# A change to a kernel

A Trainium2 kernel in raw Bass. Each change is traced through the code before it is run; then its result is given, and at the end why.

## The inputs

From the reference program:

~~~python
D_MODEL = 1024
BATCH = 1
SEQ = 256
DEPTH = 1
DEC_BATCH = 1
DEC_SEQ = 512
PAST_LEN = 128
DIFF_HEADS = 4
DIFF_HEAD_DIM = 64
DIFF_WIDTH = DIFF_HEADS * 2 * DIFF_HEAD_DIM
NA_HEADS = 8
NA_HEAD_DIM = 64
NA_WIDTH = NA_HEADS * NA_HEAD_DIM
GRID_W = 64
NA_WIN_ROWS = 8
NA_WIN_COLS = 16
NA_QCB = NA_WIN_COLS
NA_KCB = 2 * NA_WIN_COLS
NA_NCB = GRID_W // NA_QCB
GATE_WIDTH = 2 * D_MODEL
IN_SPLITS = [DIFF_WIDTH, 2 * DIFF_WIDTH, 3 * DIFF_WIDTH, 3 * DIFF_WIDTH + NA_WIDTH, 3 * DIFF_WIDTH + 2 * NA_WIDTH, 3 * DIFF_WIDTH + 3 * NA_WIDTH]
IN_WIDTH = 3 * DIFF_WIDTH + 3 * NA_WIDTH + GATE_WIDTH
T5_BUCKETS = 32
T5_MAX_DIST = 128
Q_BLOCK = 128
N_EXPERTS = 16
EXPERT_FF = 2816
CAPACITY_FACTOR = 2
EPS = 1e-6
kernel_name = "hybrid_diffattn_natten_ec_encoder"
_drawn_inputs = setup_inputs
def setup_inputs(seed: int = 0) -> dict:
    key = jax.random.key(seed)
    ks = jax.random.split(key, 24)
    f32 = jnp.float32
    def nrm(k, shape, scale):
        return scale * jax.random.normal(k, shape, f32)
    def gain(k, shape):
        return 1.0 + 0.02 * jax.random.normal(k, shape, f32)
    return {
        "x_prompt": nrm(ks[0], (BATCH, SEQ, D_MODEL), 1.0),
        "x_sample": nrm(ks[1], (DEC_BATCH, DEC_SEQ, D_MODEL), 1.0),
        "norm1_g": gain(ks[2], (DEPTH, D_MODEL)),
        "w_in": nrm(ks[3], (DEPTH, D_MODEL, IN_WIDTH), D_MODEL ** -0.5),
        "diff_q_norm": gain(ks[4], (DEPTH, DIFF_HEAD_DIM)),
        "diff_k_norm": gain(ks[5], (DEPTH, DIFF_HEAD_DIM)),
        "lambda_q1": nrm(ks[6], (DEPTH, DIFF_HEAD_DIM), 0.1),
        "lambda_k1": nrm(ks[7], (DEPTH, DIFF_HEAD_DIM), 0.1),
        "lambda_q2": nrm(ks[8], (DEPTH, DIFF_HEAD_DIM), 0.1),
        "lambda_k2": nrm(ks[9], (DEPTH, DIFF_HEAD_DIM), 0.1),
        "diff_subln_g": gain(ks[10], (DEPTH, 2 * DIFF_HEAD_DIM)),
        "rel_bias": nrm(ks[11], (T5_BUCKETS, DIFF_HEADS), 0.2),
        "na_q_norm": gain(ks[12], (DEPTH, NA_HEAD_DIM)),
        "na_k_norm": gain(ks[13], (DEPTH, NA_HEAD_DIM)),
        "na_rpb": nrm(ks[14], (DEPTH, NA_HEADS, 2 * NA_WIN_ROWS - 1, 2 * NA_WIN_COLS - 1), 0.2),
        "w_branch_diff": nrm(ks[15], (DEPTH, DIFF_WIDTH, D_MODEL), DIFF_WIDTH ** -0.5),
        "w_branch_na": nrm(ks[16], (DEPTH, NA_WIDTH, D_MODEL), NA_WIDTH ** -0.5),
        "w_out": nrm(ks[17], (DEPTH, D_MODEL, D_MODEL), D_MODEL ** -0.5),
        "norm2_g": gain(ks[18], (DEPTH, D_MODEL)),
        "w_router": nrm(ks[19], (DEPTH, D_MODEL, N_EXPERTS), D_MODEL ** -0.5),
        "w_expert_gate": nrm(ks[20], (DEPTH, N_EXPERTS, D_MODEL, EXPERT_FF), D_MODEL ** -0.5),
        "w_expert_up": nrm(ks[21], (DEPTH, N_EXPERTS, D_MODEL, EXPERT_FF), D_MODEL ** -0.5),
        "w_expert_down": nrm(ks[22], (DEPTH, N_EXPERTS, EXPERT_FF, D_MODEL), EXPERT_FF ** -0.5),
    }
def setup_inputs(seed=0):
    import zlib
    import numpy as np
    out = dict(_drawn_inputs(seed))
    spreads = {}
    factors = {'norm1_g': 2.838,
     'diff_q_norm': 4.521,
     'diff_k_norm': 3.909,
     'lambda_q1': 3.732,
     'lambda_k2': 8.0,
     'diff_subln_g': 4.205,
     'na_q_norm': 8.0,
     'na_k_norm': 8.0,
     'na_rpb': 2.69,
     'norm2_g': 3.677}
    for name, (base, spread) in spreads.items():
        noise = np.random.default_rng([zlib.crc32(name.encode()), seed]).standard_normal(out[name].shape)
        drawn = base * np.exp(spread * noise) if base else spread * noise
        out[name] = __import__('jax').numpy.asarray(drawn.astype(out[name].dtype))
    for name, factor in factors.items():
        out[name] = (out[name] * factor).astype(out[name].dtype)
    return out
~~~

## The kernel

This version passes the check below. Parts that the changes do not touch are left out, as marked.

~~~python
import math
from contextlib import ExitStack
import concourse.bass as bass
from concourse import mybir
P = 128
D = 1024
SP_, SS = 256, 512
N = SP_ + SS
NT = N // P
KD = D // P
HW = 512
FF = 2816
E = 16
HF = FF // 2
QF = FF // 4
# ... lines 16 to 18 left out
CAP = CP + CS
EPS = 1e-6
LAM0 = 0.8 - 0.6 * math.exp(0.0)
# ... lines 22 to 25 left out
WINDOWS = [0, 8, 24, 32]
# ... lines 27 to 38 left out
UNIT = 4 * 512
CHUNKS = []
for _stage, _kinds in (("pd", ("q", "k", "v")), ("pn", ("q", "k", "v")),
                       ("g", ("gate_d0", "br_d0", "gate_d1", "br_d1", "gate_n0", "br_n0", "gate_n1", "br_n1")),
                       ("o", ("out0", "out1"))):
    for _kind in _kinds:
        _at = CHUNKS[-1][2] + CHUNKS[-1][3] if CHUNKS else 0
        CHUNKS.append((_stage, _kind, _at, 1 if _kind[:2] == "br" else 2))
# ... lines 47 to 52 stand in the diff
    if _q == 2:
        XU += [("down", 0, _c) for _c in range(4)]
    XU += [("up", _q, 0), ("up", _q, 1)]
XU += [("down", 1, _c) for _c in range(4)]
# ... lines 57 to 59 left out
HR = [(0, 5), (5, 3), (8, 3)]
RAWS, SPLITS = 4, 3
def after(kind, part, c=1):
    return XU.index((kind, part, c))
# ... lines 64 to 69 left out
def use_no(kind, i):
    return [m for _, m in USES].index((kind, i))
def encoder(nc, x_prompt, x_sample, x_turned, w_in, vectors, lambdas, bias_diff, bias_prompt, bias_sample, w_branch_diff, w_branch_na,
            w_out, norm2_g, w_expert_gate, w_expert_up, w_expert_down, consts, y_prompt, y_sample):
    ctx = ExitStack()
    with ctx:
        BASE = -(-nc.sbuf_base // 64) * 64
        def at(name, off, cols, parts=P, dt=F32):
            return nc.alloc_sbuf_tensor_at(name, [parts, cols], dt, offset=BASE + 4 * off)[:, :]
        def sem(name):
            return ctx.enter_context(nc.semaphore(name))
# ... lines 81 to 90 left out
        y_tok = {"diff": at("yd", 960, NT * HW).rearrange("p (t n) -> p t n", t=NT),
                 "na": at("yn", 960 + 3072, NT * HW).rearrange("p (t n) -> p t n", t=NT)}
        hTh = at("hT_high", 7104, 6144, dt=F32R).rearrange("p (k n) -> p k n", k=KD)
        hTl = at("hT_low", 13248, 6144, dt=F32R).rearrange("p (k n) -> p k n", k=KD)
        wraw = at("w_raw", 19392, 2 * UNIT).rearrange("p (b k n) -> p b k n", b=2, k=4)
        wh = at("w_high", 23488, 2 * UNIT, dt=F32R).rearrange("p (b k n) -> p b k n", b=2, k=4)
        wl = at("w_low", 27584, 2 * UNIT, dt=F32R).rearrange("p (b k n) -> p b k n", b=2, k=4)
        qT = at("qT", 31680, 3072).rearrange("p (c n) -> p c n", c=4)
# ... lines 99 to 105 stand in the diff
        bias = at("bias", 44992, 2 * BW).rearrange("p (b n) -> p b n", b=2)
        aT = at("aT", 46784, 1024).rearrange("p (b n) -> p b n", b=2)
        s_na = at("s_na", 40896, 4 * NW).rearrange("p (b m n) -> p b m n", b=4, m=1)
        bias_w = at("bias_windows", 44992, 8 * NW).rearrange("p (b n) -> p b n", b=2)
        bias_p = [at(f"bias_prompt{i}", off, 2 * PW) for i, off in enumerate((44992, 46016, 47040, 48320))]
# ... lines 111 to 154 left out
        ss = small[:, 0:32].rearrange("p (b n) -> p b n", b=4)
        rs = small[:, 32:64].rearrange("p (b n) -> p b n", b=4)
        nss = small[:, 64:70]
        nrs = small[:, 72:78]
# ... lines 159 to 161 left out
        sm = small[:, 88:96].rearrange("p (b m) -> p b m", b=4)
        ri = small[:, 96:112].rearrange("p (b m) -> p b m", b=8)
        lam = small[:, 160:164]
# ... lines 165 to 174 left out
        PS = ctx.enter_context(nc.psum_tensor("PS", [P, 8, 512], F32))
        t_dram = nc.dram_tensor("t_dram", [N, D], F32, kind="Internal").ap()
        v_dram = nc.dram_tensor("v_dram", [SS, HW], F32, kind="Internal").ap()
        s_x = [sem(f"x_loaded{t}") for t in range(NT)]
        s_xT = [sem(f"xT_loaded{i}") for i in range(4)]
        s_cst = sem("constants_loaded")
# ... lines 181 to 188 stand in the diff
        s_lam = sem("lambda_sums_ready")
        s_lae = sem("lambda_exps_ready")
        w_loaded = [sem(f"unit_loaded{b}") for b in range(2)]
        w_high = sem("unit_high_ready")
        w_split = sem("unit_split_ready")
        w_prod = sem("unit_tile_products")
        x_loaded = [sem(f"x_unit_loaded{b}") for b in range(RAWS)]
        x_high = sem("x_unit_high_ready")
        x_split = sem("x_unit_split_ready")
        x_used = sem("x_unit_used")
        sems = {}
        def S(stage, name):
            k = f"{stage}_{name}"
            if k not in sems:
                sems[k] = sem(k)
            return sems[k]
# ... lines 205 to 207 left out
        ATT = {"diff": [(h, qt, t0, nt) for h in range(4) for (t0, nt) in GROUPS for qt in range(nt)],
               "na": [(h, qt, t0, 2) for (t0, nt) in GROUPS for h in range(8) for qt in range(nt)]}
        def bias_of(br, h, t0, qt):
            if br == "diff":
                return bias[:, h % 2, 384 - 128 * qt:]
            if t0 == 0:
                return bias_p[h // 2][:, PW * (h % 2) + 128 - 128 * qt:]
            return bias_w[:, h % 2, NW * qt:]
# ... lines 216 to 220 left out
        def product_done(eng, chunk, t):
            eng.wait_ge(w_prod, NT * (chunk[2] + chunk[3] - 1) + t + 1)
        OUT = UNITS - 4
        def out_done(eng, t, c):
# ... lines 225 to 230 stand in the diff
            return DT[XU[w][2]][1] * D if XU[w][0] == "down" else 4 * QF
        block = ctx.enter_context(nc.Block())
        @block.sync
        def _(sp):
            def src_of(stage, kind, u):
# ... lines 236 to 241 left out
                return w_in[{"pd": 0, "pn": 3}[stage] + "qkv".index(kind), u]
            def load_unit(n, src):
                sp.dma_start(wraw[:, n % 2], src.rearrange("p (k c) -> p k c", k=4)).then_inc(w_loaded[n % 2], 16)
            for u in range(2):
                for i in (2 * u, 2 * u + 1):
                    sp.dma_start(xT[:, 2 * i:2 * i + 2, :], x_turned[:, 2 * i:2 * i + 2, :]).then_inc(s_xT[i], 16)
                load_unit(u, src_of("pd", "q", u))
            for t in range(NT):
                sp.dma_start(xv[:, t, :], xsrc(x_prompt, x_sample, t)).then_inc(s_x[t], 16)
            for stage, kind, u0, nu in CHUNKS:
                for u in range(max(u0, 2), u0 + nu):
# ... lines 253 to 273 stand in the diff
                    b = w % RAWS
                    if kind == "down":
                        f0, nf = DT[c]
                        src = w_expert_down[e, q, :, f0 * D:(f0 + nf) * D]
                        dst = xraw[:, b, 0:nf * D]
                    else:
                        src = (w_expert_gate if kind == "gate" else w_expert_up)[e, q, c]
                        dst = xraw[:, b, 0:4 * QF]
                    sp.dma_start(dst, src).then_inc(x_loaded[b], 16)
        @block.gpsimd
        def _(pool):
            def load_diff(h):
                if h >= 2:
                    pool.wait_ge(S("diff", "biased"), NT * (h - 1))
                pool.dma_start(bias[:, h % 2, :], bias_diff[h]).then_inc(s_b[h % 2], 16)
            def load_prompt(i):
                pool.dma_start(bias_p[i], bias_prompt[i]).then_inc(S("na", f"bias_prompt{i}"), 16)
            def load_sample(h):
                pool.wait_ge(S("na", "biased"), 4 * (h % 2) + 4 if h < 2 else 16 + 4 * (h - 1))
                pool.dma_start(bias_w[:, h % 2, :], bias_sample[h]).then_inc(S("na", f"bias_sample{h % 2}"), 16)
# ... lines 294 to 299 left out
            rsqrt(nrs, nss, NT, S("n1", "ss"), 1, S("n1", "rs"))
            def norm_rs(stage, jobs, w):
                for j in range(jobs):
                    rsqrt(rs[:, j % 4, 0:w], ss[:, j % 4, 0:w], w, S(stage, "ss"), j + 1, S(stage, "rs"))
            norm_rs("pd", 12, 8)
            load_diff(2)
            load_diff(3)
            pool.wait_ge(S("diff", "biased"), len(ATT["diff"]))
            load_prompt(0)
            load_prompt(1)
# ... lines 310 to 317 stand in the diff
            pool.dma_start(g2b, norm2_g.to_broadcast((P, D))).then_inc(S("rt", "g2"), 16)
            def normed(t):
                rsqrt(nrs2[:, t:t + 1], nss2[:, t:t + 1], 1, S("n2", "ss"), t + 1, S("n2", "rs"))
# ... lines 321 to 323 left out
            def parts(r, r3, t0, nt):
                g = nc.gpsimd
                pool.wait_ge(S("rt", "aff"), t0 + nt)
                g.tensor_copy(r[:, :, :, 1], aff[:, t0:t0 + nt, :]).then_inc(S("rt", "pool"), 1)
                g.tensor_copy(r[:, :, :, 0], tokid[:, t0:t0 + nt].unsqueeze(2).to_broadcast((P, nt, E))
                              ).then_inc(S("rt", "pool"), 1)
                chain[0] += 2
                for m in range(3):
# ... lines 332 to 334 left out
                    if m < 2:
                        i.then_inc(S("rt", "pool"), 1)
                        pool.wait_ge(S("rt", "pool"), chain[0] + 1)
                        g.tensor_tensor(r, r, part, ALU.subtract).then_inc(S("rt", "pool"), 1)
# ... lines 339 to 348 left out
            for w in range(2):
                n = unit_width(w)
                pool.wait_ge(x_high, w + 1)
                nc.gpsimd.tensor_tensor(xl[:, w, 0:n], xraw[:, w, 0:n], xh[:, w, 0:n].bitcast(F32), ALU.subtract
# ... lines 353 to 360 left out
            def scatter(e):
                pool.wait_ge(S("x", "ye"), e + 2)
                for y, rows, idx in ((y_sample, ye[0:CS, :], idxs), (y_prompt, ye[CS:CAP, :], idxp)):
                    pool.indirect_dma_start(y, bass.IndirectOffsetOnAxis(ap=idx[:, e + 1:e + 2], axis=0), rows, None,
                                            compute_op=ALU.add).then_inc(S("x", "scattered"), 16)
# ... lines 366 to 385 left out
        def _(pe):
# ... lines 387 to 389 left out
            def split_product(out, sh, sl, mh, ml, first, last):
                mm(out, sh, mh, start=first, stop=False)
                mm(out, sh, ml, start=False, stop=False)
                return mm(out, sl, mh, start=False, stop=last)
# ... lines 394 to 398 left out
                i.then_inc(S(stage, done), 1)
            def chunk_steps(chunks):
                return [(c, u, t) for c in range(len(chunks)) for u in range(chunks[c][3]) for t in range(NT)]
# ... lines 402 to 414 stand in the diff
                pe.wait_ge(S(br, "biased" if t < 4 else "aT"), len(ATT[br]))
            def project(stage, before):
                chunks = [c for c in CHUNKS if c[0] == stage]
                steps = chunk_steps(chunks)
                def bank_free(c, t):
                    if c > 0:
                        pe.wait_ge(S(stage, "pused"), NT * (c - 1) + t + 1)
# ... lines 422 to 426 left out
                for n, (c, u, t) in enumerate(steps):
# ... lines 428 to 439 left out
            def attend(br, stage, following):
                pe.wait_ge(S(stage, "tev"), 2 * NT)
                pe.wait_ge(S(stage, "pused"), 2 * NT + 4)
                chunks = [c for c in CHUNKS if c[0] == following]
                L = ATT[br]
                nm = 2 if br == "diff" else 1
                for step in range(len(L) + 5):
                    if step < len(L):
                        h, qt, t0, nt = L[step]
                        ring = 4 // nm
                        if step >= ring:
# ... lines 451 to 458 stand in the diff
                            i = mm(PS[:, nm * (step % ring) + m, 0:nt * P], queries, keys, start=True, stop=True)
                        i.then_inc(S(br, "log"), 1)
                    a = step - 5
                    if 0 <= a < len(L):
                        h, qt, t0, nt = L[a]
                        pe.wait_ge(S(br, "aT"), a + 1)
                        if a >= 2:
# ... lines 466 to 473 stand in the diff
                            i = mm(PS[:, 6 + a % 2, 0:w], turned[:, a % 2, c * P:(c + 1) * P],
                                   values[:, h * w:(h + 1) * w], start=c == 0, stop=c == nt - 1)
                        i.then_inc(S(br, "pv"), 1)
                    a = step - 3
                    if 0 <= a < len(L):
                        h, qt, t0, nt = L[a]
                        if a == 0:
                            pe.wait_ge(S(stage, "pused"), 3 * NT)
                        pe.wait_ge(S(br, "probs"), a + 1)
                        if a >= 2:
                            pe.wait_ge(S(br, "aT"), a - 1)
                        maps = sT if br == "diff" else s_na
                        for c in range(nt):
# ... lines 487 to 489 left out
                    if step >= len(L):
                        chunk_product(chunks, 0, 0, step - len(L), hTh, hTl, lambda c, t: after_attention(br, t))
            project("pd", None)
            pe.wait_ge(s_kz, 2)
            attend("diff", "pd", "pn")
            project("pn", "diff")
            attend("na", "pn", "g")
            chunks = [c for c in CHUNKS if c[0] == "g"]
            def g_bank_free(c, t):
# ... lines 499 to 501 left out
                else:
                    after_attention("na", t)
# ... lines 504 to 516 left out
            for n, (c, u, t) in enumerate(chunk_steps(chunks)):
                kind = chunks[c][1]
                if kind == "gate_d0" and u == 1:
                    if t == 0:
                        pe.wait_ge(S("na", "out"), len(ATT["na"]))
                        pe.wait_ge(S("yd", "qn"), NT)
                    transposes("g", t, y_tok["diff"][:, t, :], "yd_t")
                if kind == "gate_n0" and u == 1:
                    transposes("g", NT + t, y_tok["na"][:, t, :], "yn_t")
# ... lines 526 to 529 left out
                sh, sl = (yTh, yTl) if kind[:2] == "br" else (hTh, hTl)
# ... lines 531 to 554 left out
            def transpose_x(t, halves=(0, 1)):
                for q in halves:
                    pe.wait_ge(S("o", "added"), OUT_ORDER.index((t, q)) + 1)
# ... lines 558 to 565 left out
            def router_logits(t, ks=range(KD)):
                if ks[0] == 0:
                    pe.wait_ge(*((S("rt", "exp"), t - 1) if t >= 2 else (S("g", "mul"), 4 * NT)))
# ... lines 569 to 705 left out
        def _(act):
            a_ = nc.scalar.activation
            unit = [0]
            def split_units(upto):
                while unit[0] < min(upto, UNITS):
                    n = unit[0]
                    act.wait_ge(w_loaded[n % 2], 16 * (n // 2 + 1))
                    if n >= OUT + 2:
                        act.wait_ge(s_phd, 6)
                    elif n >= 2:
                        act.wait_ge(w_prod, NT * (n - 1))
                    a_(split_slot(n)[0], wraw[:, n % 2], ACT.Copy).then_inc(w_high, 1)
                    unit[0] += 1
            for dst, src in ((rows, vectors), (cst, consts)):
                act.dma_start(dst, src).then_inc(s_cst, 16)
            act.dma_start(lamv, lambdas).then_inc(s_lamv, 16)
            act.wait_ge(s_cst, 32)
            for k in range(KD):
                act.wait_ge(s_xT[k // 2], 16)
                a_(hTh[:, k, :], xT[:, k, :], ACT.Copy, scale=g1[:, k:k + 1]).then_inc(S("n1", "high"), 1)
                if k % 4 == 3:
                    split_units(k // 4 + 1)
            for t in range(NT):
# ... lines 729 to 731 left out
                a_(junk, xv[:, t, :], ACT.Square, accum_out=nss[:, t:t + 1]).then_inc(S("n1", "sq"), 1)
# ... lines 733 to 736 left out
            a_(lam[:, 2:4], lam[:, 0:2], ACT.Exp).then_inc(s_lae, 1)
            def square(stage, j, src, scale=1.0):
                if j >= 2:
                    act.wait_ge(S(stage, "ss"), j - 1)
                a_(sq[:, j % 2, :], src, ACT.Square, scale=scale).then_inc(S(stage, "sq"), 1)
            def evac_t(stage, jt, g0):
# ... lines 743 to 746 left out
                if c == 0 and stage == "pn" and t >= 2:
                    for row in range(2):
                        r = 2 * (t - 2) + row
                        into = qT[:, :, SP_:N].rearrange("p c (j r q) -> p c r j q", j=4, r=8)[:, :, r]
                        i = a_(into, src.rearrange("p c (r j q) -> p c r j q", r=2, j=4)[:, :, row], ACT.Copy,
                               scale=gain)
                elif c == 0:
                    i = a_(qT[:, :, t * P:(t + 1) * P], src, ACT.Copy, scale=gain)
                else:
                    for r in range(2):
                        rows = slice(64 * r, 64 * r + 64)
                        i = a_(kT[r][rows, :, t * P:(t + 1) * P], src[rows], ACT.Copy, scale=gain[rows])
                i.then_inc(S(stage, "tev"), 1)
            def project(stage, g0):
                chunks = [c for c in CHUNKS if c[0] == stage]
                jt = 0
                for c, (_, kind, u0, nu) in enumerate(chunks):
                    split_units(u0 + nu + 1)
                    for t in range(NT):
                        j = NT * c + t
                        if c < 2:
                            product_done(act, chunks[c], t)
                            square(stage, j, PS[:, t, :], nrs[:, t:t + 1])
                        if jt <= j - 2 and jt < 2 * NT:
                            evac_t(stage, jt, g0)
                            jt += 1
# ... lines 773 to 787 stand in the diff
                        for m in range(nm):
                            v = maps[:, a % 4, m, 0:n]
# ... lines 790 to 817 stand in the diff
                act.wait_ge(signal, val)
                src = PS[:, 6 + jt % 2, :].rearrange("p (c n) -> p c n", c=4)
                if len(dst.shape) == 4:
                    src = PS[:, 6 + jt % 2, :].rearrange("p (c r q) -> p c r q", c=4, r=8)
                i = a_(dst, src, ACT.Copy) if gain is None else a_(dst, src, ACT.Copy, scale=gain)
# ... lines 823 to 826 left out
            chunks = [c for c in CHUNKS if c[0] == "g"]
            for c, (_, kind, u0, nu) in enumerate(chunks):
                split_units(u0 + nu + 1)
                if kind[:4] == "gate":
                    half = int(kind[6])
                    for t in range(NT):
                        cols = slice(t * P, (t + 1) * P)
                        if kind == "gate_d0":
                            high_t("g", t, yTh[:, :, cols], S("g", "yd_t"), t + 1, gains[:, 2:3])
                        elif kind == "gate_n0":
                            dst = yTh[:, :, cols] if t < 2 else window_order(yTh[:, :, SP_:N])[:, :, t - 2]
                            high_t("g", NT + t, dst, S("g", "yn_t"), t + 1)
# ... lines 839 to 843 left out
                        dst = mm_[:, t, half * 512:(half + 1) * 512] if kind[5] == "d" else sg_n[:, t, :]
                        a_(dst, PS[:, t, :], ACT.Sigmoid, scale=nrs[:, t:t + 1]).then_inc(S("g", "sig"), 1)
# ... lines 846 to 848 left out
                split_units(u0 + nu + 2)
# ... lines 850 to 853 left out
            split_units(UNITS)
            act.wait_ge(w_split, UNITS)
            def square_x(t):
                act.wait_ge(S("o", "added"), max(OUT_ORDER.index((t, c)) for c in range(2)) + 1)
                if t >= 2:
                    act.wait_ge(S("n2", f"stored{t % 2}"), 16 * (t // 2))
                a_(tn[:, t % 2, :], xv[:, t, :], ACT.Square, accum_out=nss2[:, t:t + 1]).then_inc(S("n2", "sq"), 1)
            def turned_x(t, halves=(0, 1)):
                for q in halves:
# ... lines 863 to 865 left out
                    a_(tT[:, t % 2, 4 * q:4 * q + 4, :], PS[:, 2 + q, :].rearrange("p (k n) -> p k n", k=4), ACT.Copy
                       ).then_inc(S("n2", "tev"), 1)
            def exp_logits(t):
                act.wait_ge(S("rt", "shift"), t + 1)
                a_(aff[:, t, :], PS[:, 4 + t % 2, 0:E], ACT.Exp, bias=rmx[:, t:t + 1], scale=nrs2[:, t:t + 1],
                   accum_out=rsm[:, t:t + 1]).then_inc(S("rt", "exp"), 1)
# ... lines 872 to 889 left out
            def unit_high(e, w):
# ... lines 891 to 893 left out
                a_(xh[:, w % SPLITS, 0:n], xraw[:, w % RAWS, 0:n], ACT.Copy).then_inc(x_high, 1)
# ... lines 895 to 900 left out
            def misc_high(what, j, n, bank):
                act.wait_ge(S("x", "misc"), n)
                c0, w = (j * 4 * CAP, 4 * CAP) if what == "tokens" else (HR[j % 3][0] * CAP, HR[j % 3][1] * CAP)
                dst = xTh if what == "tokens" else hidh
                a_(dst[:, c0:c0 + w], PS[:, bank, 0:w], ACT.Copy).then_inc(S("x", "misc_high"), 1)
            for q in range(PRE):
                misc_high("tokens", q, q + 1, 6 + q)
            def expert_body(e, last):
                for u in range(NXU):
                    if u == 0:
                        act.wait_ge(x_used, e * NXU + SPLITS)
                        act.wait_ge(S("x", "ye_free"), e + 1)
                        a_(ye.rearrange("p (h d) -> p h d", h=2), PS[0:CAP, 4:6, :], ACT.Copy,
                           scale=gate_s[:, bass.ds(e, 1)]).then_inc(S("x", "ye"), 1)
                    kind, q, c = XU[u]
                    if kind == "gate" and c == 1:
# ... lines 917 to 919 left out
                        a_(sg.rearrange("p (h f) -> p h f", h=2), PS[0:CAP, 0:2, 0:QC], ACT.Silu
# ... lines 921 to 934 left out
            a_(ye.rearrange("p (h d) -> p h d", h=2), PS[0:CAP, 4:6, :], ACT.Copy,
               scale=gate_s[:, E:E + 1]).then_inc(S("x", "ye"), 1)
        @block.vector
        def _(dve):
            v = nc.vector
            def link(ins):
                chain_count[0] += 1
                ins.then_inc(s_dv, 1)
                dve.wait_ge(s_dv, chain_count[0])
            unit = [0]
            def low(out, src, high):
                return v.tensor_tensor(out, src, high.bitcast(F32), ALU.subtract)
            def split_units(upto):
                while unit[0] < min(upto, UNITS):
                    n = unit[0]
                    dve.wait_ge(w_high, n + 1)
                    high, lows = split_slot(n)
                    low(lows, wraw[:, n % 2], high).then_inc(w_split, 1)
                    unit[0] += 1
            dve.sem_inc(x_split, RAWS - 1)
            dve.wait_ge(s_cst, 32)
            def mean_eps(out, in_, w, done):
                return v.tensor_scalar(out, in_, 1.0 / w, EPS, ALU.mult, ALU.add).then_inc(done, 1)
            for k in range(KD):
                dve.wait_ge(S("n1", "high"), k + 1)
                v.scalar_tensor_tensor(hTl[:, k, :], xT[:, k, :], g1[:, k:k + 1], hTh[:, k, :].bitcast(F32), ALU.mult,
                                       ALU.subtract).then_inc(S("n1", "tev"), 1)
                if k % 4 == 3:
                    split_units(k // 4 + 1)
            dve.wait_ge(S("n1", "sq"), NT)
            mean_eps(nss, nss, D, S("n1", "ss"))
            dve.wait_ge(S("n1", "tev"), KD)
            dve.sem_inc(s_phd, 1)
            for r in range(2):
                v.memset(kT[r][64 * (1 - r):64 * (2 - r)], 0.0).then_inc(s_kz, 1)
            dve.wait_ge(s_lamv, 16)
            for m in range(2):
                i = v.tensor_tensor(lamv[:, 2 * m, :], lamv[:, 2 * m, :], lamv[:, 2 * m + 1, :], ALU.mult)
            link(i)
            for m in range(2):
                i = v.tensor_reduce(lam[:, m:m + 1], lamv[:, 2 * m, :], AX.X, ALU.add)
            i.then_inc(s_lam, 1)
            dve.wait_ge(s_lam, 1)
# ... lines 978 to 984 stand in the diff
                    dve.wait_ge(S(stage, "qn"), j - 3)
                link(v.tensor_reduce(ss[:, j % 4, 0:heads], sq[:, j % 2, :].rearrange("p (h d) -> p h d", h=heads),
                                     AX.X, ALU.add))
                mean_eps(ss[:, j % 4, 0:heads], ss[:, j % 4, 0:heads], hd, S(stage, "ss"))
            def scale_q(stage, j, dst, src, heads, hd):
                dve.wait_ge(S(stage, "rs"), j + 1)
                r = rs[:, j % 4, 0:heads].unsqueeze(2).to_broadcast((P, heads, hd))
                return v.tensor_tensor(dst.rearrange("p (h d) -> p h d", h=heads),
                                       src.rearrange("p (h d) -> p h d", h=heads), r, ALU.mult
                                       ).then_inc(S(stage, "qn"), 1)
            def scale_proj(stage, j):
# ... lines 996 to 998 left out
                r = rs[:, j % 4, 0:8].unsqueeze(2).to_broadcast((P, 8, 64))
                v.scalar_tensor_tensor(qn[:, j % 2, :].rearrange("p (h d) -> p h d", h=8),
                                       PS[:, j % NT, :].rearrange("p (h d) -> p h d", h=8), nrs[:, j % NT:j % NT + 1],
# ... lines 1002 to 1007 stand in the diff
                    split_units(u0 + nu + 1)
                    for t in range(NT):
                        j = NT * c + t
                        if c < 2:
                            reduce_sq(stage, j, 8, 64)
# ... lines 1013 to 1024 stand in the diff
                L = ATT[br]
                nm = 2 if br == "diff" else 1
# ... lines 1027 to 1032 stand in the diff
                        if qt == 0 and t0 == 0:
                            dve.wait_ge(*((s_b[h % 2], 16 * (h // 2 + 1)) if br == "diff" else
                                          (S("na", f"bias_prompt{h // 2}"), 16)))
                        elif qt == 0 and br == "na":
                            dve.wait_ge(S("na", f"bias_sample{h % 2}"), 16 * (h // 2 + 1))
# ... lines 1038 to 1040 left out
                        table = bias_of(br, h, t0, qt)[:, 0:n]
                        for m in range(nm):
                            i = v.tensor_tensor_reduce(
                                out=maps[:, a % 4, m, 0:n], in0=PS[:, nm * (a % (4 // nm)) + m, 0:n],
                                in1=table,
                                scale=-1.0, scalar=3.0e38, op0=ALU.add, op1=ALU.min,
# ... lines 1047 to 1090 stand in the diff
                dve.wait_ge(S(stage, "high"), jt + 1)
                src = PS[:, 6 + jt % 2, :].rearrange("p (c n) -> p c n", c=4)
                if len(dl.shape) == 4:
                    src = PS[:, 6 + jt % 2, :].rearrange("p (c r q) -> p c r q", c=4, r=8)
                if gain is None:
                    i = low(dl, src, dh)
                else:
                    dl2, dh2 = dl, dh.bitcast(F32)
                    i = v.scalar_tensor_tensor(dl2, src, gain, dh2, ALU.mult, ALU.subtract)
                i.then_inc(S(stage, "tev"), 1)
            def merged_low(j):
                t, q = j % NT, j // NT
                dst = (slice(None), slice(4 * q, 4 * q + 4), slice(t * P, (t + 1) * P))
                low_t("o", j, hTl[dst], hTh[dst])
            chunks = [c for c in CHUNKS if c[0] == "g"]
            for c, (_, kind, u0, nu) in enumerate(chunks):
                split_units(u0 + nu + 1)
                for t in range(NT):
                    cols = slice(t * P, (t + 1) * P)
# ... lines 1110 to 1117 left out
                if kind[:2] == "br":
                    half = int(kind[4])
                    for t in range(NT):
                        product_done(dve, chunks[c], t)
                        dve.wait_ge(S("g", "sig"), NT * (c // 2) + t + 1)
                        m = mm_[:, t, half * 512:(half + 1) * 512]
                        if kind[3] == "d":
                            v.tensor_tensor(m, m, PS[:, t, :], ALU.mult).then_inc(S("g", "mul"), 1)
                        else:
                            g = sg_n[:, t, :]
                            link(v.tensor_tensor(g, g, PS[:, t, :], ALU.mult))
                            v.tensor_tensor(m, m, g, ALU.add).then_inc(S("g", "mul"), 1)
                        if kind == "br_n1" and t >= 2:
                            merged_low(NT + t - 2)
                split_units(u0 + nu + 2)
# ... lines 1133 to 1136 left out
            split_units(UNITS)
            v.tensor_tensor(wrt_v, wrt_v, g2.unsqueeze(2).to_broadcast((P, KD, E)), ALU.mult).then_inc(S("rt", "weights"), 1)
# ... lines 1139 to 1141 left out
            def add_x(t, c):
# ... lines 1143 to 1146 left out
                v.tensor_tensor(xs, xs, PS[:, out_bank(t, c), :], ALU.add).then_inc(S("o", "added"), 1)
# ... lines 1148 to 1154 left out
            def softmax(t):
# ... lines 1156 to 1158 left out
                v.tensor_tensor(rmx[:, r], rmx[:, r], nrs2[:, r], ALU.mult).then_inc(S("rt", "shift"), 1)
                dve.wait_ge(S("rt", "exp"), t + 1)
                link(v.reciprocal(rrs[:, r], rsm[:, r]))
                v.tensor_scalar(aff[:, t, :], aff[:, t, :], rrs[:, r], None, ALU.mult).then_inc(S("rt", "aff"), 1)
# ... lines 1163 to 1168 left out
            def ranks(out, sel, cum, w):
                link(v.tensor_tensor(sel, out, zero.to_broadcast((E, w)), ALU.is_lt))
                link(v.tensor_tensor_scan(cum, one.to_broadcast((E, w)), sel, 0.0, ALU.mult, ALU.add))
                v.tensor_tensor(cum, cum, sel, ALU.mult).then_inc(S("rt", "rank"), 1)
# ... lines 1173 to 1256 left out
            def misc_low(what, j, n, n_high, bank):
                dve.wait_ge(S("x", "misc_high"), n_high)
                c0, w = (j * 4 * CAP, 4 * CAP) if what == "tokens" else (HR[j % 3][0] * CAP, HR[j % 3][1] * CAP)
                dh, dl = (xTh, xTl) if what == "tokens" else (hidh, hidl)
                low(dl[:, c0:c0 + w], PS[:, bank, 0:w], dh[:, c0:c0 + w]).then_inc(S("x", "misc_read"), 1)
# ... lines 1262 to 1374 left out
~~~

## The check

Each version is built for the chip and then run in the instruction-level simulator with its race detector on. The run must end, and the outputs must be finite and agree with the reference within bounds. A version can fail by a data race, a semaphore race, a deadlock, NaN or inf, wrong values, a read of memory that it has not written, or a refusal by the build. The simulator fills memory that was never written with NaN and refuses most reads of bytes that still belong to an earlier tile. The race detector takes semaphore waits and drains, with what follows from them, as order. Queue order serves between TensorE's matmuls and transposes, except in the row-tile case below; on another engine it does not order a compute instruction's write after an earlier compute instruction's read, whatever the distance. It also counts as data races, when nothing orders them, two engines on one PSUM bank and 32-partition quadrant, reads included; two matmuls from different row tiles of one tiling mode into one bank and quadrant; and two Pool instructions in which different Q7 cores both read or both write the same 16 partitions, the cores being counted from each operand's start partition. A wait on an engine's compute instruction covers its earlier compute instructions. Most reads of SBUF or PSUM bytes last written under another tensor's name are refused, padding included.

## Change 1, to the kernel above

~~~diff
--- before.py
+++ after.py
@@ -47,6 +47,7 @@
 UNITS = CHUNKS[-1][2] + CHUNKS[-1][3]
 OUT_ORDER = [(0, 0), (1, 0), (0, 1), (1, 1)] + [(_t, _c) for _t in range(2, NT) for _c in range(2)]
 START_EARLY = 5
+V_ORDER = {"pd": [0, 1, 2, 3, 4, 5], "pn": [2, 3, 4, 5, 0, 1]}
 XU = []
 for _q in range(4):
     XU += [("gate", _q, 0), ("gate", _q, 1)]
@@ -99,7 +100,7 @@
         kT = [at(f"kT{r}", off, 3072).rearrange("p (c n) -> p c n", c=4) for r, off in enumerate((34752, 49280))]
         vv = at("v", 37824, 3072).rearrange("p (t n) -> p t n", t=NT)
         vw = [at(f"v_windows{i}", off, 2048).rearrange("p (w h n) -> p w h n", w=2, h=2)
-              for i, off in enumerate((38848, 42944))]
+              for i, off in enumerate((42944, 38848))]
         sT = at("s", 40896, 4096).rearrange("p (b m n) -> p b m n", b=4, m=2)
         sq = at("sq", 40896, 1024).rearrange("p (b n) -> p b n", b=2)
         qn = at("qn", 41920, 1024).rearrange("p (b n) -> p b n", b=2)
@@ -181,8 +182,8 @@
         s_lamv = sem("lambdas_loaded")
         s_kz = sem("keys_zeroed")
         s_b = [sem(f"bias_loaded{b}") for b in range(2)]
-        s_vst = sem("values_stored")
-        s_vw = sem("value_windows_loaded")
+        s_vst = [sem(f"values_stored{half}") for half in range(2)]
+        s_vw = [sem(f"value_windows_loaded{i}") for i in range(2)]
         s_pha = sem("act_done_with_stage")
         s_phd = sem("dve_done_with_stage")
         s_dv = sem("dve_chain")
@@ -225,6 +226,8 @@
             eng.wait_ge(w_prod, NT * OUT + 2 * OUT_ORDER.index((t, c)) + 2)
         def out_bank(t, c):
             return OUT_ORDER.index((t, c)) % 2
+        def second_unit(br):
+            return [c[2] for c in CHUNKS if c[0] == {"diff": "pn", "na": "g"}[br]][0] + 1
         def split_slot(n):
             return (wh_o[:, n - OUT - 2], wl_o[:, n - OUT - 2]) if n >= OUT + 2 else (wh[:, n % 2], wl[:, n % 2])
         def unit_width(w):
@@ -253,21 +256,24 @@
                     sp.wait_ge(w_split, u - 1)
                     load_unit(u, src_of(stage, kind, u - u0))
                 if kind == "gate_d0":
-                    for t in range(2, NT):
-                        sp.wait_ge(S("pn", "pused"), 2 * NT + t + 1)
-                        sp.dma_start(v_dram[(t - 2) * P:(t - 1) * P, :], vv[:, t, :]).then_inc(s_vst, 16)
-                    sp.wait_ge(s_vst, 64)
                     grid = v_dram.rearrange("(r c) n -> r c n", c=GW)
-                    for j, c0 in enumerate(WINDOWS):
-                        for half in range(2):
-                            sp.dma_start(vw[j // 2][:, j % 2, half, :], grid[4 * half:4 * half + 4, c0:c0 + 32, :]
-                                         ).then_inc(s_vw, 16)
+                    for half in range(2):
+                        for t in range(2 + 2 * half, 4 + 2 * half):
+                            sp.wait_ge(S("pn", "pused"), 2 * NT + V_ORDER["pn"].index(t) + 1)
+                            sp.dma_start(v_dram[(t - 2) * P:(t - 1) * P, :], vv[:, t, :]
+                                         ).then_inc(s_vst[half], 16)
+                    for half, j in ((0, 0), (0, 1), (1, 0), (1, 1), (0, 2), (0, 3), (1, 2), (1, 3)):
+                        c0 = WINDOWS[j]
+                        sp.wait_ge(s_vst[max(half, j // 2)], 32)
+                        sp.dma_start(vw[j // 2][:, j % 2, half, :], grid[4 * half:4 * half + 4, c0:c0 + 32, :]
+                                     ).then_inc(s_vw[j // 2], 16)
                 if kind == "out0":
                     sp.wait_ge(S("g", "yn_t"), NT)
                     for t in range(NT):
                         sp.dma_start(xv[:, t, :], xsrc(x_prompt, x_sample, t)).then_inc(s_x[t], 16)
             stage_done(sp, 6)
             sp.wait_ge(S("o", "m_t"), 2 * NT)
+            sp.wait_ge(w_high, UNITS)
             with sp.Fori(0, E) as e:
                 for w, (kind, q, c) in enumerate(XU):
                     sp.wait_ge(x_split, e * NXU + w + 1)
@@ -310,8 +316,8 @@
             pool.wait_ge(S("diff", "out"), len(ATT["diff"]))
             load_prompt(2)
             load_prompt(3)
+            norm_rs("pn", 12, 8)
             norm_rs("yd", NT, 4)
-            norm_rs("pn", 12, 8)
             for h in range(8):
                 load_sample(h)
             pool.wait_ge(S("o", "m_t"), 2 * NT)
@@ -402,13 +408,14 @@
             def chunk_product(chunks, c, u, t, sh, sl, bank_free):
                 stage, kind, u0, nu = chunks[c]
                 n = u0 + u
+                tile = V_ORDER[stage][t] if kind == "v" else t
                 if t == 0:
                     pe.wait_ge(w_split, n + 1)
                 if u == 0:
                     bank_free(c, t)
                 for k in range(4):
-                    i = split_product(PS[:, t, :], sh[:, 4 * u + k, t * P:(t + 1) * P],
-                                      sl[:, 4 * u + k, t * P:(t + 1) * P], wh[:, n % 2, k], wl[:, n % 2, k],
+                    i = split_product(PS[:, t, :], sh[:, 4 * u + k, tile * P:(tile + 1) * P],
+                                      sl[:, 4 * u + k, tile * P:(tile + 1) * P], wh[:, n % 2, k], wl[:, n % 2, k],
                                       u == 0 and k == 0, u == nu - 1 and k == 3)
                 i.then_inc(w_prod, 1)
             def after_attention(br, t):
@@ -451,8 +458,9 @@
                             pe.wait_ge(S(br, "biased"), step - ring + 1)
                         for m in range(nm):
                             c, r = (h, m) if br == "diff" else (h // 2, h % 2)
-                            queries = qT[:, c, (t0 + qt) * P:(t0 + qt + 1) * P]
-                            keys = kT[r][:, c, t0 * P:(t0 + nt) * P]
+                            half = slice(64 * r, 64 * r + 64) if br == "diff" else slice(None)
+                            queries = qT[half, c, (t0 + qt) * P:(t0 + qt + 1) * P]
+                            keys = kT[r][half, c, t0 * P:(t0 + nt) * P]
                             if br == "na" and t0 == 2:
                                 keys = kT[r][:, c, SP_:N].rearrange("p (r c) -> p r c", c=GW)[
                                     :, :, WINDOWS[qt]:WINDOWS[qt] + 32]
@@ -466,8 +474,8 @@
                             pe.wait_ge(S(br, "out"), a - 1)
                         w = P if br == "diff" else 64
                         windowed = br == "na" and t0 == 2
-                        if windowed and h == 0 and qt == 0:
-                            pe.wait_ge(s_vw, 16 * 8)
+                        if windowed and h == 0 and qt % 2 == 0:
+                            pe.wait_ge(s_vw[qt // 2], 16 * 4)
                         turned = aT if br == "diff" else aT_na
                         for c in range(nt):
                             values = vw[qt // 2][:, qt % 2, c, :] if windowed else vv[:, t0 + c, :]
@@ -773,15 +781,22 @@
                     while c == 1 and jt < 2 * NT:
                         evac_t(stage, jt, g0)
                         jt += 1
-                    split_units(u0 + nu + 2)
+                    if kind == "v" and stage == "pn":
+                        act.wait_ge(S("pn", "ss"), 2 * NT)
+                        for t in range(NT):
+                            square("yd", t, y_tok["diff"][:, t, :])
+                    if kind != "v":
+                        split_units(u0 + nu + 2)
                 act.wait_ge(S(stage, "tev"), 2 * NT)
                 act.sem_inc(s_pha, 1)
             def attend(br):
                 L = ATT[br]
                 nm = 2 if br == "diff" else 1
                 maps, turned = (sT, aT) if br == "diff" else (s_na, aT_na)
-                for step in range(len(L) + 3):
+                for step in range(len(L) + 5):
                     a = step
+                    if step == len(L) + 1:
+                        split_units(second_unit(br) + 1)
                     if a < len(L):
                         n = L[a][3] * P
                         act.wait_ge(S(br, "biased"), a + 1)
@@ -790,28 +805,25 @@
                             i = a_(v, v, ACT.Exp, bias=mx[:, a % 4, m:m + 1], scale=-1.0,
                                    accum_out=sm[:, a % 4, m:m + 1])
                         i.then_inc(S(br, "exp"), 1)
-                    a = step - 1
-                    if br == "diff" and 0 <= a < len(L):
-                        n = L[a][3] * P
-                        act.wait_ge(S(br, "ratio"), a + 1)
-                        v = sT[:, a % 4, 1, 0:n]
-                        a_(v, v, ACT.Copy, scale=ri[:, a % 8, 1:2]).then_inc(S(br, "second"), 1)
                     a = step - 3
-                    if a >= 0:
+                    if 0 <= a < len(L):
                         n = L[a][3] * P
                         act.wait_ge(S(br, "tr"), a + 1)
                         if a >= 2:
                             act.wait_ge(S(br, "pv"), a - 1)
                         a_(turned[:, a % 2, 0:n], PS[:, 4 + a % 2, 0:n], ACT.Copy).then_inc(S(br, "aT"), 1)
+                    a = step - 5
+                    if br == "diff" and a >= 0:
+                        h, qt, t0, nt = L[a]
+                        act.wait_ge(S(br, "pv"), a + 1)
+                        a_(y_tok[br][:, t0 + qt, h * P:(h + 1) * P], PS[:, 6 + a % 2, 0:P], ACT.Copy,
+                           scale=ri[:, a % 8, 0:1]).then_inc(S(br, "out"), 1)
                 act.wait_ge(S(br, "aT"), len(L))
                 act.sem_inc(s_pha, 1)
             act.wait_ge(S("n1", "rs"), 1)
             project("pd", 0)
             attend("diff")
             act.wait_ge(S("diff", "out"), len(ATT["diff"]))
-            for t in range(NT):
-                square("yd", t, y_tok["diff"][:, t, :])
-            act.wait_ge(S("yd", "ss"), NT)
             project("pn", 3)
             attend("na")
             def high_t(stage, jt, dst, signal, val, gain=None):
@@ -978,7 +990,8 @@
             for c, s_ in ((0, 0.125), (2, 1.0 - LAM0), (3, 0.125)):
                 i = v.tensor_scalar(gains[:, c:c + 1], gains[:, c:c + 1], s_, None, ALU.mult)
             dve.wait_ge(s_lae, 1)
-            link(v.scalar_tensor_tensor(lam[:, 0:1], lam[:, 2:3], LAM0, lam[:, 3:4], ALU.add, ALU.subtract))
+            link(v.scalar_tensor_tensor(lam[:, 0:1], lam[:, 3:4], LAM0, lam[:, 2:3], ALU.subtract,
+                                        ALU.subtract))
             def reduce_sq(stage, j, heads, hd):
                 dve.wait_ge(S(stage, "sq"), j + 1)
                 if j >= 4:
@@ -1002,6 +1015,14 @@
                                        r, ALU.mult, ALU.mult).then_inc(S(stage, "qn"), 1)
                 dve.wait_ge(S(stage, "qn"), j + 1)
                 dve.sem_inc(S(stage, "pused"), 1)
+            def norm_y(t):
+                reduce_sq("yd", t, 4, 128)
+                if t > 0:
+                    y = y_tok["diff"][:, t - 1, :]
+                    scale_q("yd", t - 1, y, y, 4, 128)
+                if t == NT - 1:
+                    y = y_tok["diff"][:, t, :]
+                    scale_q("yd", t, y, y, 4, 128)
             def project(stage):
                 chunks = [c for c in CHUNKS if c[0] == stage]
                 for c, (_, kind, u0, nu) in enumerate(chunks):
@@ -1013,12 +1034,15 @@
                             if t > 0:
                                 scale_proj(stage, j - 1)
                         else:
+                            tile = V_ORDER[stage][t]
                             product_done(dve, chunks[c], t)
-                            v.tensor_scalar(vv[:, t, :], PS[:, t, :], nrs[:, t:t + 1], None, ALU.mult
+                            v.tensor_scalar(vv[:, tile, :], PS[:, t, :], nrs[:, tile:tile + 1], None, ALU.mult
                                             ).then_inc(S(stage, "pused"), 1)
+                            if stage == "pn":
+                                norm_y(t)
                     if c < 2:
                         scale_proj(stage, NT * c + NT - 1)
-                    split_units(u0 + nu + 2)
+                        split_units(u0 + nu + 2)
                 dve.wait_ge(S(stage, "pused"), 3 * NT)
                 dve.sem_inc(s_phd, 1)
             def attend(br):
@@ -1027,6 +1051,8 @@
                 maps = sT if br == "diff" else s_na
                 for step in range(len(L) + 5):
                     a = step
+                    if step == len(L) + 1:
+                        split_units(second_unit(br) + 1)
                     if a < len(L):
                         h, qt, t0, nt = L[a]
                         n = nt * P
@@ -1047,44 +1073,30 @@
                                 accum_out=mx[:, a % 4, m:m + 1])
                         i.then_inc(S(br, "biased"), 1)
                     a = step - 1
-                    if 0 <= a < len(L):
-                        n = L[a][3] * P
+                    if br == "na" and 0 <= a < len(L):
                         dve.wait_ge(S(br, "exp"), a + 1)
-                        if br == "diff":
-                            link(v.reciprocal(ri[:, a % 8, :], sm[:, a % 4, :]))
-                            v.tensor_tensor(ri[:, a % 8, 1:2], ri[:, a % 8, 1:2], lam[:, 0:1], ALU.mult
-                                            ).then_inc(S(br, "ratio"), 1)
-                        else:
-                            v.reciprocal(ri[:, a % 8, 0:1], sm[:, a % 4, 0:1]).then_inc(S(br, "probs"), 1)
+                        v.reciprocal(ri[:, a % 8, 0:1], sm[:, a % 4, 0:1]).then_inc(S(br, "probs"), 1)
                     a = step - 2
                     if br == "diff" and 0 <= a < len(L):
                         n = L[a][3] * P
-                        dve.wait_ge(S(br, "second"), a + 1)
-                        v.scalar_tensor_tensor(sT[:, a % 4, 0, 0:n], sT[:, a % 4, 0, 0:n], ri[:, a % 8, 0:1],
-                                               sT[:, a % 4, 1, 0:n], ALU.mult, ALU.subtract
+                        dve.wait_ge(S(br, "exp"), a + 1)
+                        link(v.reciprocal(ri[:, a % 8, :], sm[:, a % 4, :]))
+                        link(v.scalar_tensor_tensor(ri[:, a % 8, 1:2], ri[:, a % 8, 1:2], lam[:, 0:1],
+                                                    sm[:, a % 4, 0:1], ALU.mult, ALU.mult))
+                        v.scalar_tensor_tensor(sT[:, a % 4, 0, 0:n], sT[:, a % 4, 1, 0:n], ri[:, a % 8, 1:2],
+                                               sT[:, a % 4, 0, 0:n], ALU.mult, ALU.add
                                                ).then_inc(S(br, "probs"), 1)
                     a = step - 5
-                    if 0 <= a < len(L):
+                    if br == "na" and 0 <= a < len(L):
                         h, qt, t0, nt = L[a]
                         dve.wait_ge(S(br, "pv"), a + 1)
-                        w = P if br == "diff" else 64
-                        dst = y_tok[br][:, t0 + qt, h * w:(h + 1) * w]
-                        if br == "diff":
-                            i = v.tensor_copy(dst, PS[:, 6 + a % 2, 0:w])
-                        else:
-                            i = v.tensor_scalar(dst, PS[:, 6 + a % 2, 0:w], ri[:, a % 8, 0:1], None, ALU.mult)
-                        i.then_inc(S(br, "out"), 1)
+                        v.tensor_scalar(y_tok[br][:, t0 + qt, h * 64:(h + 1) * 64], PS[:, 6 + a % 2, 0:64],
+                                        ri[:, a % 8, 0:1], None, ALU.mult).then_inc(S(br, "out"), 1)
                 dve.wait_ge(S(br, "out"), len(L))
                 dve.sem_inc(s_phd, 1)
             dve.wait_ge(S("n1", "rs"), 1)
             project("pd")
             attend("diff")
-            for t in range(NT + 1):
-                if t < NT:
-                    reduce_sq("yd", t, 4, 128)
-                if t > 0:
-                    y = y_tok["diff"][:, t - 1, :]
-                    scale_q("yd", t - 1, y, y, 4, 128)
             project("pn")
             attend("na")
             def low_t(stage, jt, dl, dh, gain=None):
~~~

### Trace

1. Hunks in diff order.
   - `V_ORDER`: tile order for the v chunk.
   - `vw` offsets swapped: `vw[0]` at 42944, `vw[1]` at 38848.
   - `s_vst`, `s_vw`: now two semaphores each.
   - `second_unit(br)`: 7 for diff, 13 for na.
   - SP: stores and window loads split by half; new wait `w_high >= UNITS`.
   - Pool: pn norm before yd norm.
   - PE: `tile` selects the stationary columns; diff logits use 64 rows; window waits split.
   - ACT: yd squares move into the pn v chunk, unit splits move into attention, the `second` copy goes, and ACT writes diff `out`.
   - DVE: `lam` sign, `norm_y`, v tile index, split positions, new ratio arithmetic, diff `out` dropped.

2. Arithmetic. `lam` becomes `(lam3 - LAM0) - lam2`, the negative of the old value. `ri[1]` becomes (1/s1)·(−λ)·s0, and the map is p1·ri1 + p0 = p0 − λ(s0/s1)p1. ACT's `scale=ri[:, a % 8, 0:1]` multiplies by 1/s0, giving p0/s0 − λp1/s1, the old result. The three dependent DVE steps are joined by `link`, whose wait supplies the order the Trainium skill's VectorE page requires for a same-engine read after write. The bias and minimum still keep the exponents at or below zero, so s0 and s1 are finite and nonzero.

3. Rings of `sm`, `mx`, `ri`, `sT` in diff. Could `sm[a%4]` be rewritten by exp(a+4) before DVE reads it at step a+2? ACT first waits `biased >= a+5`, which DVE issues at step a+4; that covers the earlier reads. `mx` for a+4 is written after DVE at step a+3 waited `exp >= a+2`, which covers exp(a). `ri[a%8]` is rewritten at step a+10 after `exp >= a+9`; ACT issues exp(a+8) after out(a), so the old reader is done. For `sT[a%4]` the guard before `biased` lies in lines 1038 to 1040, left out. The PE chain is probs(a), then tr(a), so a wait on tr there would also cover DVE's read of map 1. No printed line shows a fault.

4. ACT's diff `out`. At step 5, a=0: it waits `pv >= 1`, reads bank 6 and writes `y_tok`. PE pv(2) waits `out >= 1` before reusing bank 6. The middle trips alternate banks 6 and 7. The last out is at step len+4, inside the extended range. `ri` is safe through pv, tr, probs. DVE still has `dve.wait_ge(S(br, "out"), len(L))`, so anything relying on `s_phd` or on DVE's later pn work remains behind the final bank read.

5. Deadlock among PE, ACT and DVE in attention? At step s, exp(s) needs biased(s), DVE step s. probs(s−2) needs exp(s−2), already issued. PE step s issues logits s, pv(s−5) needing aT(s−5) from ACT step s−2, then tr(s−3) needing probs(s−3) from DVE step s−1. ACT then does aT(s−3) and out(s−5). Each need points to the same or an earlier step, without a printed cycle.

6. Delayed splits. pd v is units 4 and 5; at its start `split_units(7)` still prepares unit 6, and steps len to len+4 multiply only unit 6. Unit 7 comes at step len+1: ACT waits `w_prod >= 36`, unit 5 complete, so wh slot 1 is free. DVE waits `w_high >= 8`; ACT reached that after step len, needing only probs(len−3), already out. SP loaded unit 7 after `w_split >= 6`. For na: unit 13 needs `w_prod >= 72`, unit 11 complete; its load needs `w_split >= 12`, and unit 11 is split at the end of the k chunk. The load stands before SP's window block. No circular wait.

7. Row halves. The m=0 logits use partitions 0–63, m=1 uses 64–127; queries and keys start together, a legal row position. Do two row tiles share a bank? With ring 2, m=0 writes banks 0 and 2 and m=1 writes 1 and 3: never the same bank. One `log` increment sits on m=1. Does it cover m=0? The Trainium skill's tensor engine page states that matmuls, row-packed included, complete in program order and that one increment on the last is sound. Bank reuse is behind `biased`; the following full-array products are behind `after_attention`. The removed 64 rows multiplied zeros, so values agree; na still uses all rows and the memset remains.

8. V order. For pn, bank 0 holds tile 2, bank 3 tile 5, bank 4 tile 0, bank 5 tile 1. PE uses `tile` in both stationary operands, DVE in both `vv` and `nrs`. Bank waits stay by t. SP waits pused 13, 14 for tiles 2, 3 and 15, 16 for tiles 4, 5: `V_ORDER["pn"].index(t)` gives 0 to 3. The offsets match.

9. Windows. `vv` tiles 2–5 occupy 38848–40896, exactly `vw[1]`. Could a load overwrite an unstored tile? Every j=2,3 load waits `s_vst[1] >= 32`, and SP already passed `s_vst[0] >= 32`. A half is grid rows 0–3, tiles 2 and 3, 32 on its semaphore. `vw[0]` at 42944 lies over sT ring places 2 and 3, dead after diff; sq (40896–41920) and qn (to 42944) end below it. Each `s_vw` gets four loads, 64, and PE waits 64 at qt 0 and qt 2. Tiles 0 and 1 are the only `vv` still read in na.

10. yd inside pn v. Does `sq` collide with pn jobs? ACT waits `pn ss >= 12` first; from t=2 `square` waits yd `ss`. It reads `y_tok` after the retained `diff out` wait. `ss` and `rs` are reused after DVE's last pn scale waited pn rs 12 and its `qn`; Pool's yd job waits yd ss. At t=4 `reduce_sq` waits yd qn 1, and three are already issued. At t=5 both tiles 4 and 5 are scaled. Pool now serves pn before yd, matching DVE; the old Pool order would have hung.

11. ACT's v chunk. `split_units(13)` needs `w_prod >= 66`, unit 10; PE's banks need only k's pused, which DVE gives before its own split. ACT then squares while DVE walks t. pn `sq` follows `diff out` directly now, and out implies that PE finished with sT. The added `w_high` wait is reached by `split_units(UNITS)` on ACT.

12. No printed access fails. The riskiest new one is the earlier `vw[1]` load over `vv`; `sp.wait_ge(s_vst[max(half, j // 2)], 32)` closes it, with the half-0 wait already passed. The remaining doubt is the guards in left-out lines. The forecast is a pass.

Verdict before the run: it passes the check (chance of passing: 84 in 100).

### Result

The version passed the check. It also gave the right result on a Trainium2 chip.

## Why change 1 passed

A near version failed with a data race:

~~~text
RaceCondition: Single-core race (core 0)
WRITE(v_windows0_69) without proper synchronization with prior op READ(v_68) that updates values_stored1 to 16, but this WRITE only waited on values_stored1 >= 0. Both are SDMA packets (numbered per (queue, engine) ring, over the whole run, in the order their producers registered them): prior is packets on HWDGE queue of SP (qSPDynamicHW) engines 0,1,2,3,4,5,6,7,8,9,10,11,12,13,14,15 (#26 on engine 0); current is packets on HWDGE queue of SP (qSPDynamicHW) engines 0,1,2,3 (#29 on engine 0): the two DMAs spray these bytes over their engines differently (or the simulator does not know which engi [cut]
[cut]
~~~

From that version to this one (the hunks that bear on the fault; 2 others are left out):

~~~diff
--- before.py
+++ after.py
@@ -101,5 +101,5 @@
         vv = at("v", 37824, 3072).rearrange("p (t n) -> p t n", t=NT)
         vw = [at(f"v_windows{i}", off, 2048).rearrange("p (w h n) -> p w h n", w=2, h=2)
-              for i, off in enumerate((38848, 42944))]
+              for i, off in enumerate((42944, 38848))]
         sT = at("s", 40896, 4096).rearrange("p (b m n) -> p b m n", b=4, m=2)
         sq = at("sq", 40896, 1024).rearrange("p (b n) -> p b n", b=2)
@@ -263,9 +263,9 @@
                             sp.dma_start(v_dram[(t - 2) * P:(t - 1) * P, :], vv[:, t, :]
                                          ).then_inc(s_vst[half], 16)
-                    for half in range(2):
-                        sp.wait_ge(s_vst[half], 32)
-                        for j, c0 in enumerate(WINDOWS):
-                            sp.dma_start(vw[j // 2][:, j % 2, half, :], grid[4 * half:4 * half + 4, c0:c0 + 32, :]
-                                         ).then_inc(s_vw, 16)
+                    for half, j in ((0, 0), (0, 1), (1, 0), (1, 1), (0, 2), (0, 3), (1, 2), (1, 3)):
+                        c0 = WINDOWS[j]
+                        sp.wait_ge(s_vst[max(half, j // 2)], 32)
+                        sp.dma_start(vw[j // 2][:, j % 2, half, :], grid[4 * half:4 * half + 4, c0:c0 + 32, :]
+                                     ).then_inc(s_vw[j // 2], 16)
                 if kind == "out0":
                     sp.wait_ge(S("g", "yn_t"), NT)
~~~

The easiest place to break is the value windows, because one of the two `vw` buffers lies over values that SP is still storing.

`vv` starts at 37824 with 512 words per tile, so tiles 2 to 5 fill 38848 to 40896. In the near version `vw[0]` stood there, and all half-0 loads waited only on `s_vst[0]`. Window 1's half 0 goes to 38848 + 1024 = 39872, which is tile 4, the first tile counted on `s_vst[1]`. The message fits: a write of `v_windows0` against a read of `v` that takes `values_stored1` to 16, after waiting only for 0.

The passing version puts `vw[1]` over those tiles, with `vw[0]` at 42944, clear of `vv`. `sp.wait_ge(s_vst[max(half, j // 2)], 32)` makes windows 2 and 3 wait for `s_vst[1]`, and SP has already passed `s_vst[0] >= 32`. All four stores are therefore complete before their bytes are overwritten.

The rule is on the Trainium skill's page "DMA: Bandwidth & Descriptors": one queue does not order two DMAs, while a full completion count does. The message shows the two spread over 16 and 4 engines.

The trace in hindsight. Step 9 decided it, with the right bytes and the right wait.

Step 6 is false in "needing only probs(len−3)". In diff, ACT at step len also waits for `pv` to reach len−4 before writing `out`. That product is issued at PE step len, so no cycle follows.

Step 10's "waited pn rs 12" rests on left-out lines, since the opening of `scale_proj` is not printed. Step 3 left the guard on `sT` open for the same reason. The passing run settles both for the simulator; the chip run gave the right result.

To carry over. When DMA loads reuse bytes that other DMAs are still storing, map each load's destination to the stored tiles and check that its wait covers the completion of every store whose bytes it overwrites, as well as of those whose output it reads.
